# A change to a kernel

A Trainium2 kernel in raw Bass for eight cores. Each change is traced through the code before it is run; then its result is given, and at the end why.

## The inputs

From the reference program:

~~~python
D_MODEL = 1024
BATCH = 8
SEQ = 2048
DEPTH = 2
CTX_LEN = 256
GRID_W = 64
INNER = D_MODEL
HEAD_DIM = 64
A_WIDTH = INNER // 2
B_WIDTH = INNER - A_WIDTH
B_HEADS = B_WIDTH // HEAD_DIM
B_KV_HEADS = B_HEADS // 4
KV_WIDTH = B_KV_HEADS * HEAD_DIM
CONV_WIDTH = 31
Q_BLOCK = 128
ROPE_THETA = 10000.0
C_WIDTH = INNER // 2
C_GROUPS = 4
C_GROUP_DIM = C_WIDTH // C_GROUPS
D_WIDTH = INNER - C_WIDTH
D_HEADS = D_WIDTH // HEAD_DIM
NA_ROWS = 8
NA_COLS = 16
EPS = 1e-6
NEG_INF = -1e30
N_AB = (DEPTH + 1) // 2
N_CD = DEPTH // 2
AB_Q_OFF = 2 * A_WIDTH
AB_K_OFF = AB_Q_OFF + B_WIDTH
AB_V_OFF = AB_K_OFF + KV_WIDTH
AB_Z_OFF = AB_V_OFF + KV_WIDTH
AB_IN = AB_Z_OFF + INNER
CD_Q_OFF = C_WIDTH
CD_K_OFF = CD_Q_OFF + D_WIDTH
CD_V_OFF = CD_K_OFF + D_WIDTH
CD_Z_OFF = CD_V_OFF + D_WIDTH
CD_IN = CD_Z_OFF + INNER
def setup_inputs(seed: int = 0) -> dict:
    key = jax.random.key(seed)
    ks = iter(jax.random.split(key, 32))
    nrm = lambda shape, s: jax.random.normal(next(ks), shape, jnp.float32) * s
    gain = lambda shape: 1.0 + nrm(shape, 0.05)
    return {
        "x": nrm((BATCH, SEQ, D_MODEL), 1.0),
        "c": nrm((BATCH, D_MODEL), 1.0),
        "ctx": nrm((BATCH, CTX_LEN, D_MODEL), 1.0),
        "c_ctx": nrm((D_MODEL,), 1.0),
        "ab_w_ada": nrm((N_AB, D_MODEL, 3 * D_MODEL), 0.5 * D_MODEL ** -0.5),
        "ab_b_ada": nrm((N_AB, 3 * D_MODEL), 0.01),
        "ab_norm_g": gain((N_AB, D_MODEL)),
        "ab_w_in": nrm((N_AB, D_MODEL, AB_IN), D_MODEL ** -0.5),
        "ab_conv_w": nrm((N_AB, CONV_WIDTH, A_WIDTH), CONV_WIDTH ** -0.5),
        "ab_conv_b": nrm((N_AB, A_WIDTH), 0.01),
        "ab_ln_g": gain((N_AB, A_WIDTH)),
        "ab_ln_b": nrm((N_AB, A_WIDTH), 0.01),
        "ab_q_norm_g": gain((N_AB, HEAD_DIM)),
        "ab_k_norm_g": gain((N_AB, HEAD_DIM)),
        "ab_w_out": nrm((N_AB, INNER, D_MODEL), INNER ** -0.5),
        "cd_w_ada": nrm((N_CD, D_MODEL, 3 * D_MODEL), 0.5 * D_MODEL ** -0.5),
        "cd_b_ada": nrm((N_CD, 3 * D_MODEL), 0.01),
        "cd_norm_g": gain((N_CD, D_MODEL)),
        "cd_w_in": nrm((N_CD, D_MODEL, CD_IN), D_MODEL ** -0.5),
        "cd_w_fourier": nrm((N_CD, C_GROUPS, C_GROUP_DIM, C_GROUP_DIM), C_GROUP_DIM ** -0.5),
        "cd_rpb": nrm((N_CD, D_HEADS, 2 * NA_ROWS - 1, 2 * NA_COLS - 1), 0.1),
        "cd_w_out": nrm((N_CD, INNER, D_MODEL), INNER ** -0.5),
        "final_norm_g": gain((D_MODEL,)),
    }
~~~

## The kernel

This version passes the check below. Parts that the changes do not touch are left out, as marked.

~~~python
import numpy as np
from contextlib import ExitStack
import ml_dtypes
import concourse.bass as bass
import concourse.mybir as mybir
from concourse.bass_utils import run_bass_kernel_spmd
F32 = mybir.dt.float32
BF16 = mybir.dt.bfloat16
AF = mybir.ActivationFunctionType
ALU = mybir.AluOpType
AX = mybir.AxisListType
D = 1024
S = 2048
LC = 256
T = S + LC
NT = 18
NTL = 16
KC = 8
# ... lines 19 to 21 left out
NEG = -30000.0
# ... lines 23 to 31 left out
    def alloc(self, free_shape, dtype):
        n = int(np.prod(free_shape))
        sz = 4 if dtype == F32 else 2
        self.off = (self.off + 63) // 64 * 64
        nb = n * sz
        assert self.off + nb <= self.n, (self.off, nb, self.n)
        v = self.t[:, self.off // 2:(self.off + nb) // 2]
        self.off += nb
        if dtype == F32:
            v = v.bitcast(F32)
        if len(free_shape) == 2:
            v = v.rearrange("p (a b) -> p a b", a=free_shape[0])
        elif len(free_shape) == 3:
            v = v.rearrange("p (a b c) -> p a b c", a=free_shape[0], b=free_shape[1])
        return v
class Own:
    def __init__(self, sem):
        self.sem = sem
# ... lines 50 to 94 left out
def build():
    nc = bass.Bass("TRN2", target_bir_lowering=False)
    stack = ExitStack()
    def din(name, shape, dt=F32):
        return nc.dram_tensor(name, list(shape), dt, kind="ExternalInput").ap()
    def sb(name, shape, dt):
        return stack.enter_context(nc.sbuf_tensor(name, list(shape), dt))
    def sem(name):
        return stack.enter_context(nc.semaphore(name))
    plist, na_packs = na_patterns()
    NP = len(plist)
    x = din("x", [S, D])
    ctx = din("ctx", [LC, D])
# ... lines 108 to 112 left out
    w_ada_d = [din("w_ada0", [D, 3072]), din("w_ada1", [D, 3072])]
    ada0_rows_d = din("ada0_rows", [3, D])
    rows_b_d = din("rows_b", [8, 2, 512])
    rows_g_d = din("rows_g", [2, 2, 512])
    w_in_d = [din("w_in0", [D, AB_IN]), din("w_in1", [D, CD_IN])]
    w_out_d = [din("w_out0", [D, D]), din("w_out1", [D, D])]
# ... lines 119 to 124 left out
    fg_d = din("final_g", [D])
    xs1 = nc.dram_tensor("xs1", [S, D], F32, kind="Internal").ap()
    ada_rows = nc.dram_tensor("ada_rows", [2, 4 * D], F32, kind="Internal").ap()
    out_d = nc.dram_tensor("out", [S, D], F32, kind="ExternalOutput").ap()
# ... lines 129 to 132 left out
    GATE = sb("GATE", [128, 2, D], F32)
    XTB = sb("XTB", [128, 2 * D], F32)
    XT = [XTB[:, 0:D], XTB[:, D:2 * D]]
    VT = sb("VT", [128, NV], F32)
    NJUNK = sb("NJUNK", [128, D], BF16)
# ... lines 138 to 144 left out
    BLKM = sb("BLKM", [128, 128], BF16)
    EPSC = sb("EPSC", [128, 1], F32)
    SS = sb("SS", [128, NT], F32)
    MSQ = sb("MSQ", [128, NT], F32)
    RS = sb("RS", [128, NT], F32)
    SC32 = sb("SC32", [128, 16], F32)
    CCSC = sb("CCSC", [128, 256], BF16)
    WC = sb("WC", [128, 4, 128], BF16)
    AR_BYTES = 88 * 1024
    ARt = sb("ARENA", [128, AR_BYTES // 2], BF16)
    AR = Arena(ARt, AR_BYTES)
    PSt = [stack.enter_context(nc.psum_tensor(f"PS{i}", [128, 1024], F32)) for i in range(4)]
    def bank(i):
        return PSt[i // 2][:, (i % 2) * 512:(i % 2 + 1) * 512]
    def bankb(i):
        return bank(i).bitcast(BF16)
    s_bar = sem("phase_ends")
    o_act, o_dve, o_pool = Own(sem("act_own")), Own(sem("dve_own")), Own(sem("pool_own"))
    d_w0, d_w1 = sem("w0_landed"), sem("w1_landed")
    W0_LOADS = ['conv', 'z0', 'na_v', 'out1']
    W1_LOADS = ['q0', 'four', 'out1']
    w0_at = {n: 16 * (i + 1) for i, n in enumerate(W0_LOADS)}
    w1_at = {n: 16 * (i + 1) for i, n in enumerate(W1_LOADS)}
    phase_no = {}
    def phase_end(e, name):
        k = phase_no.get(name, 0) + 1
        phase_no[name] = k
        e.drain().then_inc(s_bar, 1)
        e.wait_ge(s_bar, 5 * k)
    def wload(pool, Wt, s, src, c0, n, d0=0):
        pool.dma_start(out=Wt[:, :, d0:d0 + n],
                       in_=src.rearrange("(k q) n -> q k n", q=128)[:, :, c0:c0 + n]).then_inc(s, 16)
    d_id, d_vl, d_cw4, d_c16 = sem("ident_landed"), sem("vecs_landed"), sem("convw_landed"), sem("ccsc_wc_landed")
    su_pe, su_dve, su_act, su_pool = sem("setup_pe"), sem("setup_dve"), sem("setup_act"), sem("setup_pool")
    AR.reset()
    COS = AR.alloc([T], F32)
    SIN = AR.alloc([T], F32)
    KT = AR.alloc([T], BF16)
    VA0 = AR.alloc([NT, 192], BF16)
    a_qt = AR.off
    QT = AR.alloc([4, T], BF16)
    a_glu = AR.off
    GLB = AR.alloc([4, 2352], BF16)
    a_temps = AR.off
    AR.off = a_qt
    ROWS32 = AR.alloc([3, D], F32)
    VL = AR.alloc([128], F32)
    AR.off = a_temps
    XEXTRA = [AR.alloc([D], F32), AR.alloc([D], F32)]
    AR.off = a_temps + 14 * 1024
    GBC = AR.alloc([D], F32)
    YTf = YT[:].rearrange("p c t -> p (c t)")
    SLOT = [YTf[:, 4096 * i:4096 * (i + 1)].rearrange("p (k n) -> p k n", k=KC) for i in range(4)]
    SCR = YTf[:, 16384:18432].rearrange("p (a b) -> p a b", a=16)
    HB0 = [YTf[:, 0:1024], YTf[:, 1024:2048]]
    S0X = YTf[:, 2048:4096].bitcast(F32)
    A0X = YTf[:, 12288:14336].bitcast(F32)
    GROW = YTf[:, 14336:15360].bitcast(F32)
    SCRW = YTf[:, 15360:16384].rearrange("p (k r w) -> p k r w", k=KC, w=2)
    ROWT = YTf[:, 16384:17408].bitcast(F32)
    BROW = YTf[:, 17408:18432].bitcast(F32)
    XS2 = [YTf[:, 8192:10240].bitcast(F32), YTf[:, 10240:12288].bitcast(F32)]
    A0 = [GATE[:, 0, :], A0X]
# ... lines 208 to 214 stand in the diff
    nm_sq, nm_ms, nm_rs, nm_t, nm_hb = sem("norm_squares"), sem("norm_meansq"), sem("norm_rstd"), sem("norm_scaled"), sem("norm_h")
    nm_tr, nm_ev = sem("norm_transposed"), sem("ht_written")
    ar_pe, ar_b, ar_t, ar_st = sem("row_products"), sem("row_bias_landed"), sem("rows_done"), sem("rows_stored")
    xt_at, xt_count = {}, [0, 0, 0, 0]
# ... lines 219 to 226 stand in the diff
    def xsrc(l, t):
        if l == 0:
            return x[t * 128:(t + 1) * 128, :] if t < NTL else ctx[(t - NTL) * 128:(t - NTL + 1) * 128, :]
        return xs1[t * 128:(t + 1) * 128, :]
    def xn0(t):
        if t % 4 < 2:
            return XT[t % 4]
        return XEXTRA[t - 2] if t < 4 else XS2[t % 4 - 2]
    def wsel(t):
        return 0 if t < NTL else 1
    def sp_x0(sp, t):
        if t in (6, 7):
            sp.wait_ge(ad_pe, 8)
        elif t >= 4:
            sp.wait_ge(nm_hb, t - 3)
        sp.dma_start(out=xn0(t), in_=xsrc(0, t)).then_inc(d_x[xslot('norm0', t)], 16)
    def act_square0(act, t):
        act.wait_ge(d_x[xslot('norm0', t)], xt_at['norm0', t])
        if t > 0:
            act.wait_ge(nm_sq, t)
        if t >= 10 and t % 4 == 2:
            act.wait_ge(px_out, 5 * ((t - 6) // 4 - 1) + 3)
        act.activation(NJUNK[:], xn0(t), AF.Square, accum_out=SS[:, t:t + 1]).then_inc(nm_sq, 1)
    def act_ht(act, n, t):
        act.wait_ge(nm_tr, n + 1)
        bk = 5 if n < NT else 7
        act.activation(HT[:, :, t * 128:(t + 1) * 128], bankb(bk).rearrange("p (k q) -> p k q", k=KC), AF.Copy).then_inc(nm_ev, 1)
    def pool_rstd(pool, n, t):
        pool.wait_ge(nm_sq, n + 1)
        pool.tensor_scalar(MSQ[:, t:t + 1], SS[:, t:t + 1], 1.0 / D, EPS, op0=ALU.mult, op1=ALU.add).then_inc(nm_ms, 1)
        pool.wait_ge(nm_ms, n + 1)
        pool.tensor_tensor(RS[:, t:t + 1], MSQ[:, t:t + 1], NHB[:, 0:1], op=ALU.pow).then_inc(nm_rs, 1)
    def dve_modulate0(dve, t):
        dve.wait_ge(nm_rs, t + 1)
        if t == 0:
            dve.wait_ge(ad_s, 6)
        dve.scalar_tensor_tensor(xn0(t), xn0(t), RS[:, t:t + 1], A0[wsel(t)], op0=ALU.mult, op1=ALU.mult).then_inc(nm_t, 1)
        dve.wait_ge(nm_t, t + 1)
        if t >= 2:
            dve.wait_ge(nm_tr, t - 1)
        if t >= 8 and t % 4 == 0:
            dve.wait_ge(px_out, 5 * (t // 4 - 1))
        dve.tensor_tensor(HB0[t % 2], xn0(t), S0[wsel(t)], op=ALU.add).then_inc(nm_hb, 1)
    def pe_transpose0(pe, t):
        pe.wait_ge(nm_hb, t + 1)
        if t > 0:
            pe.wait_ge(nm_ev, t)
        for k in range(KC):
            m = pe.transpose(bankb(5)[:, k * 128:(k + 1) * 128], HB0[t % 2][:, k * 128:(k + 1) * 128], identb[:])
        m.then_inc(nm_tr, 1)
    def sp_setup(sp):
        sp.dma_start(out=ident32[:], in_=ident_d).then_inc(d_id, 16)
        sp.dma_start(out=VL[0:NV, :], in_=vecs).then_inc(d_vl, 16)
        sp.dma_start(out=ROWS32[0:1], in_=ada0_rows_d.rearrange("(o r) n -> o r n", o=1)).then_inc(d_rw, 16)
        for t in range(4):
            sp_x0(sp, t)
        sp.dma_start(out=MASK32[:], in_=mask32_d).then_inc(d_cw4, 16)
        sp.dma_start(out=W4T[:], in_=conv_w4_d).then_inc(d_cw4, 16)
# ... lines 285 to 291 stand in the diff
        wload(pool, W1, d_w1, w_in_d[0], 1024, 512)
        for c0, c1 in ((0, 15), (2063, 2078), (2334, 2352)):
            pool.memset(GLB[:, :, c0:c1], 0.0).then_inc(cv_z, 1)
        pool.memset(VA0, 1.0).then_inc(cv_z, 1)
        for t in range(4):
            pool_rstd(pool, t, t)
        pool_row_load(pool, 0)
        pool_rstd(pool, 4, 4)
        pool_rstd(pool, 5, 5)
        pool.dma_start(out=CCSC[:], in_=ccsc_d).then_inc(d_c16, 16)
        pool.dma_start(out=WC[:], in_=w_four_d.rearrange("g m e -> m g e")).then_inc(d_c16, 16)
    def pe_setup(pe):
        pe.wait_ge(d_id, 16)
        pe.wait_ge(d_vl, 16)
        pe.transpose(bank(0)[:, 0:NV], VL[0:NV, :], ident32[0:NV, 0:NV]).then_inc(su_pe, 1)
        pe.wait_ge(d_rw, 16)
        pe.wait_ge(su_dve, 1)
        for half in range(2):
            m = pe.matmul(bank(6 + half), ONE32[0:1, :], ROWS32[0:1, 2, half * 512:(half + 1) * 512], start=True, stop=True)
        m.then_inc(ad_g, 1)
        pe.wait_ge(su_dve, 5)
        for blk, w in ((0, 0), (0, 1), (1, 0), (1, 1), (2, 0), (3, 0), (2, 1), (3, 1)):
            if (blk, w) == (2, 1):
# ... lines 315 to 321 stand in the diff
        pe.wait_ge(ad_s, 6)
        for t in range(4):
            pe_transpose0(pe, t)
    def dve_setup(dve):
        dve.memset(ONE32[:], 1.0).then_inc(su_dve, 1)
        dve.memset(ONESM[:], 1.0 / 512.0)
        dve.memset(EPSC[:], EPS)
        o_dve(dve.memset(BLKM[0:64, 64:128], 0.0))
        dve.memset(BLKM[64:128, 0:64], 0.0)
        dve.memset(BLKM[0:64, 0:64], 1.0 / 64.0)
        dve.memset(BLKM[64:128, 64:128], 1.0 / 64.0).then_inc(su_dve, 1)
        dve.wait_ge(d_id, 16)
        dve.tensor_copy(identb[:], ident32[:]).then_inc(su_dve, 1)
        dve.wait_ge(su_pe, 1)
        dve.tensor_copy(VT[:], bank(0)[:, 0:NV]).then_inc(su_dve, 1)
        dve.wait_ge(su_act, 1)
        dve.tensor_copy(SCR, SC32[:, 0:16].unsqueeze(2).broadcast_to([128, 16, 128])).then_inc(su_dve, 1)
        def scale(w, half):
            dve.wait_ge(ad_pe, 5 + half + 2 * w)
            sl = slice(half * 512, (half + 1) * 512)
            dve.scalar_tensor_tensor(A0[w][:, sl], bank(2 + half + 4 * w), 1.0, GBC[:, sl], op0=ALU.add, op1=ALU.mult).then_inc(ad_a, 1)
        dve.wait_ge(ad_s, 2)
        scale(0, 0)
        scale(0, 1)
        dve.wait_ge(ad_a, 2)
        for t in range(3):
            dve_modulate0(dve, t)
        scale(1, 0)
        scale(1, 1)
        dve.tensor_copy(SCRW, SC32[:, 0:16].rearrange("p (w k) -> p k w", w=2).unsqueeze(2).broadcast_to([128, 8, 64, 2])).then_inc(ad_w, 1)
        dve_modulate0(dve, 3)
    def act_setup(act):
        act.preload_act_table_set('silu_and_others')
        act.wait_ge(su_dve, 4)
        act.activation(SC32[:], VT[:, 0:16], AF.Silu).then_inc(su_act, 1)
        def shift(w, half):
            act.wait_ge(ad_pe, 1 + 2 * half + w)
            act.activation(S0[w][:, half * 512:(half + 1) * 512], bank(half + 4 * w), AF.Copy).then_inc(ad_s, 1)
        act.wait_ge(ad_g, 1)
        for half in range(2):
            act.activation(GBC[:, half * 512:(half + 1) * 512], bank(6 + half), AF.Copy).then_inc(ad_s, 1)
        for t in range(4):
            act_square0(act, t)
            if t == 1:
                shift(0, 0)
                shift(1, 0)
        shift(0, 1)
        shift(1, 1)
        for t in range(4):
            if t >= 2:
                act_square0(act, t + 2)
            act_ht(act, t, t)
    def pool_row_load(pool, r):
        if r == 0:
            pool.wait_ge(ad_pe, 8)
        else:
            pool.wait_ge(ar_pe, r)
        l, c0 = (0, 2048 + 512 * r) if r < 2 else (1, 512 * (r - 2))
        pool.dma_start(out=SLOT[1], in_=w_ada_d[l].rearrange("(k q) n -> q k n", q=128)[:, :, c0:c0 + 512]).then_inc(d_ar, 16)
    def sp_row_bias(sp, r):
        if r == 0:
            sp.wait_ge(ad_pe, 8)
        else:
            sp.wait_ge(ar_t, ROW_T[r - 1])
        sp.dma_start(out=BROW[0:2, :], in_=rows_b_d[r]).then_inc(ar_b, 16)
# ... lines 387 to 390 left out
        sp.dma_start(out=ada_rows[:, r * 512:(r + 1) * 512], in_=ROWT[0:2, :]).then_inc(ar_st, 16)
    ROW_T = [1, 2, 3, 4, 6, 8, 9, 10]
    ROW_B = [16, 32, 48, 64, 96, 128, 144, 160]
    def pe_row(pe, r):
# ... lines 395 to 400 left out
        for k in range(KC):
            m = pe.matmul(bank(7), SCRW[:, k].rearrange("p r w -> p (r w)"), SLOT[1][:, k, :], start=(k == 0), stop=(k == KC - 1))
        m.then_inc(ar_pe, 1)
    def dve_row(dve, r):
# ... lines 405 to 408 left out
        dve.tensor_tensor(ROWT[0:2, :], bank(7)[0:2, :], BROW[0:2, :], op=ALU.add).then_inc(ar_t, 1)
        if r in (4, 5):
            dve.wait_ge(ar_t, ROW_T[r] - 1)
            dve.scalar_tensor_tensor(ROWT[0:2, :], ROWT[0:2, :], 1.0, GROW[0:2, :], op0=ALU.add, op1=ALU.mult).then_inc(ar_t, 1)
# ... lines 413 to 419 left out
    AR.off = a_temps
# ... lines 421 to 426 left out
    UQ = [SIGs[0], SIGs[1], NJUNK[:].bitcast(F32), T1s[0], T1s[1]]
# ... lines 428 to 430 left out
    AR.off = a_temps
# ... lines 432 to 438 left out
    def pool_l0(pool):
        for b in range(5):
            for t in range(4 * b + 6, min(4 * b + 10, NT)):
                pool_rstd(pool, t, t)
# ... lines 443 to 459 left out
        sp.dma_start(out=COS, in_=rope_d[0]).then_inc(d_rope, 16)
        sp.dma_start(out=SIN, in_=rope_d[1]).then_inc(d_rope, 16)
# ... lines 462 to 541 left out
    def act_l0(act):
        def from_x(q):
# ... lines 544 to 547 left out
            act.activation(SQs[q % 2][:, 0:n], bank(2 + q % 2)[:, 0:n], AF.Square).then_inc(px_sq, 1)
            if q % 5 < 2:
                act.wait_ge(cv_glu, 4 * (q // 5) + 3 + q % 5)
            elif q % 5 == 2:
                act.wait_ge(nm_sq, min(4 * (q // 5) + 10, NT))
# ... lines 553 to 566 left out
        for b, (b0, bn) in enumerate(BLOCKS):
            act.preload_act_table_set('sigmoid_and_others')
            for cc in range(4):
# ... lines 570 to 579 left out
                if cc >= 1 and t - 1 < NT:
                    act_ht(act, t - 1, t - 1)
                if cc == 3 and t < NT:
                    act_ht(act, t, t)
# ... lines 584 to 595 left out
    def dve_l0(dve):
        dve.wait_ge(cv_z, 3)
        def turn(q):
# ... lines 599 to 607 left out
            dve.tensor_tensor(U, U, COS[:, b0:b0 + bn], op=ALU.mult).then_inc(px_c, 1)
            dve.tensor_tensor(XS, XS, SIN[:, b0:b0 + bn], op=ALU.mult).then_inc(px_sin, 1)
        def finish(q):
# ... lines 611 to 614 left out
            k = o_dve(dve.tensor_tensor(U, U, XS, op=ALU.add))
# ... lines 616 to 618 left out
            dve.tensor_tensor(out, U, RRQ[q % 3][:, 0:bn], op=ALU.mult).then_inc(px_out, 1)
        for b, (b0, bn) in enumerate(BLOCKS):
            pos = 15 + b0 if b0 < S else 2078
            for cc in range(4):
# ... lines 623 to 627 left out
                dve.tensor_tensor(GLB[:, cc, pos:pos + bn], bank(VBANK[n % 2])[:, 0:bn], SIGs[n % 2][:, 0:bn], op=ALU.mult).then_inc(cv_glu, 1)
# ... lines 629 to 638 left out
        dve.tensor_tensor(WQ, MASK32[:].unsqueeze(1).broadcast_to([128, 128, 32]), W4.unsqueeze(2).broadcast_to([128, 128, 32]),
                          op=ALU.mult).then_inc(cv_wq, 1)
    at_s, at_e, at_v, at_d, at_r, at_y = (sem("scores_done"), sem("exp_done"), sem("values_done"), sem("denominators"), sem("recips"),
                                          sem("y_written"))
    AR.off = 0
    PTs = [AR.alloc([2, 512], BF16) for _ in range(4)]
    DEN = AR.alloc([512], F32)
    UNITS = []
    for b in range(4):
        UNITS += [(b, 0), (b, 1), (4, b), (b, 2), (b, 3)]
    STEPS0 = []
    for u, (b, p) in enumerate(UNITS):
# ... lines 651 to 663 left out
    def pe_attn(pe):
# ... lines 665 to 678 left out
        def values(n):
# ... lines 680 to 682 left out
            if first and u >= 2:
                pe.wait_ge(at_y, u - 1)
# ... lines 685 to 692 left out
            m.then_inc(at_v, 1)
        def taps(i, r):
            cc, hf, b = TAPJOBS[i]
            p0, pn = OUTB[b]
            p0 -= HALVES[hf][0]
            if i == 0 and r == 0:
                pe.wait_ge(cv_wq, 1)
            if r == 0:
                pe.wait_ge(cv_x4[hf], 256 * (cc + 1))
                if i >= 1:
                    pe.wait_ge(cv_out, i)
            for j in range(2 * r, 2 * r + 2):
                for g in range(4):
                    m = pe.matmul(bank(7)[32 * g:32 * (g + 1), 0:pn], WQ[:, cc * 32 + g * 8 + j, :],
                                  X4s[hf][:, g, p0 + 4 * j:p0 + 4 * j + pn], start=(j == 0), stop=(j == 7))
            if r == 3:
                m.then_inc(cv_tap, 1)
        for n in range(3):
            scores(n)
        for n in range(1, len(STEPS0), 2):
            if n + 2 < len(STEPS0):
                scores(n + 2)
            values(n - 1)
            values(n)
            if n + 3 < len(STEPS0):
                scores(n + 3)
            for i in (n - 1, n):
                if i in tap_part:
                    taps(*tap_part[i])
    assert len(STEPS0) % 2 == 0
    def act_attn(act):
        act.preload_act_table_set('natural_log_exp_and_others')
        for n, (u, b, p, kt, first, last) in enumerate(STEPS0):
            qn = BLOCKS[b][1]
            act.wait_ge(at_s, n + 1)
            if n >= 4:
                act.wait_ge(at_v, n - 3)
            act.activation(PTs[n % 4][:, :, 0:qn], PSt[n % 2][:, :].rearrange("p (a n) -> p a n", a=2)[:, :, 0:qn],
                           AF.Exp, scale=0.125).then_inc(at_e, 1)
    def dve_attn(dve):
        def divide(u):
            b, p = UNITS[u]
            q0, qn = BLOCKS[b]
            dve.wait_ge(at_v, unit_end[u])
            if u > 0:
                dve.wait_ge(at_y, u)
            dve.tensor_copy(DEN[:, 0:qn], bank(6)[:, 0:qn]).then_inc(at_d, 1)
            dve.wait_ge(at_d, u + 1)
            dve.reciprocal(DEN[:, 0:qn], DEN[:, 0:qn]).then_inc(at_r, 1)
            dve.wait_ge(at_r, u + 1)
            dve.tensor_tensor(YT[:, 4 + p, q0:q0 + qn], bank(4 + u % 2)[:, 0:qn], DEN[:, 0:qn], op=ALU.mult).then_inc(at_y, 1)
        def tap_out(i):
            cc, hf, b = TAPJOBS[i]
            b0, bn = BLOCKS[b]
            dve.wait_ge(cv_tap, i + 1)
            dve.tensor_scalar(YT[:, cc, b0:b0 + bn], bank(7)[:, 0:bn], VT[:, V_CB + cc:V_CB + cc + 1], None, op0=ALU.add).then_inc(cv_out, 1)
        ends = {n: u for u, n in unit_end.items()}
        for n in range(1, len(STEPS0) + 1):
            if n in ends:
                divide(ends[n])
            if n - 1 in tap_at:
                tap_out(tap_at[n - 1])
    ln_sq, ln_mean, ln_var, ln_m2, ln_mn = sem("ln_squares"), sem("ln_mean"), sem("ln_meansq"), sem("ln_m2"), sem("ln_mn")
# ... lines 756 to 766 stand in the diff
    MNs = [AR.alloc([512], F32), AR.alloc([512], F32)]
    LT1 = [AR.alloc([512], F32), AR.alloc([512], F32)]
    HB1a = AR.alloc([D], BF16)
    LSQa = AR.alloc([4, 512], BF16)
    assert AR.off <= a_glu
    AR.off = a_glu
    WO = AR.alloc([KC, D], BF16)
    M2 = AR.alloc([512], F32)
    assert AR.off <= a_temps
    AR.off = a_temps
    A1 = AR.alloc([2, D], F32)
    S1 = AR.alloc([2, D], F32)
    LSQ = [LSQa, AR.alloc([4, 512], BF16)]
    HB1 = [HB1a, AR.alloc([D], BF16), HB1c]
    AR.off = 0
    d_wo, d_fz, d_g1 = sem("w_out0_landed"), sem("four_z_weights_landed"), sem("gate1_landed")
    def sp_out0(sp):
        sp.wait_ge(cv_tap, 20)
        sp.wait_ge(ar_st, 128)
        for w in range(2):
# ... lines 787 to 816 stand in the diff
            if b > 0:
                pe.wait_ge(ln_mn, b)
            else:
                pe.wait_ge(at_e, len(STEPS0))
                pe.wait_ge(cv_out, 20)
            for cc in range(4):
                m = pe.matmul(bank(0)[:, 0:bn], ONESM[:], YT[:, cc, b0:b0 + bn], start=(cc == 0), stop=(cc == 3))
            m.then_inc(ln_mean, 1)
            pe.wait_ge(ln_sq, b + 1)
            if b > 0:
                pe.wait_ge(ln_ve, b)
            for cc in range(4):
                m = pe.matmul(bank(1)[:, 0:bn], ONESM[:], LSQ[b % 2][:, cc, 0:bn], start=(cc == 0), stop=(cc == 3))
            m.then_inc(ln_var, 1)
        def gate(b, c):
            b0, bn = BLOCKS[b]
            u = 8 * b + 2 * (c % 4) + c // 4
            if u >= 2:
                pe.wait_ge(lz_act, u - 1)
            for k in range(KC):
                m = pe.matmul(bank(2 + u % 2)[:, 0:bn], W0[:, k, c * 128:(c + 1) * 128], HT[:, k, b0:b0 + bn],
                              start=(k == 0), stop=(k == KC - 1))
            m.then_inc(lz_pe, 1)
        def project(t):
            b = t // 4
            if t == 4 * b:
                pe.wait_ge(lp_y, 4 * (b + 1))
                pe.wait_ge(lb_y, 4 * (b + 1))
            if t == 0:
                pe.wait_ge(d_wo, 16)
                pe.wait_ge(at_y, len(UNITS))
            for half in range(2):
                u = 2 * t + half
                if u >= 3:
                    pe.wait_ge(lo_t, u - 2)
                for k in range(KC):
                    m = pe.matmul(bank(4 + u % 3), YT[:, k, t * 128:(t + 1) * 128], WO[:, k, half * 512:(half + 1) * 512],
                                  start=(k == 0), stop=(k == KC - 1))
                m.then_inc(lo_pe, 1)
        def turn(t):
            pe.wait_ge(nm_hb, NT + t + 1)
            pe.wait_ge(nm_ev, NT + t)
            for k in range(KC):
                m = pe.transpose(bankb(7)[:, k * 128:(k + 1) * 128], HB1[t % 3][:, k * 128:(k + 1) * 128], identb[:])
            m.then_inc(nm_tr, 1)
        stats(0)
        pe.wait_ge(d_w0, w0_at['z0'])
        for b in range(5):
            for j in range(4):
                gate(b, j)
                gate(b, 4 + j)
                t = 4 * (b - 1) + j
                if t >= 3:
                    turn(t - 3)
                if t >= 0:
                    project(t)
                if j == 1 and b + 1 < 5:
                    stats(b + 1)
        for t in (16, 17):
            turn(t - 3)
            project(t)
        for t in (15, 16, 17):
            turn(t)
    def act_out0(act):
        def squares(b):
            b0, bn = BLOCKS[b]
            if b >= 2:
                act.wait_ge(ln_var, b - 1)
            for cc in range(4):
                i = act.activation(LSQ[b % 2][:, cc, 0:bn], YT[:, cc, b0:b0 + bn], AF.Square)
            i.then_inc(ln_sq, 1)
        def stats(b):
            b0, bn = BLOCKS[b]
            act.wait_ge(ln_mean, b + 1)
            if b >= 1:
                act.wait_ge(ln_ve, b)
            act.activation(M2[:, 0:bn], bank(0)[:, 0:bn], AF.Square).then_inc(ln_m2, 1)
            if b >= 2:
                act.wait_ge(lp_y, 4 * (b - 1))
            act.activation(MNs[b % 2][:, 0:bn], bank(0)[:, 0:bn], AF.Copy).then_inc(ln_mn, 1)
            act.preload_act_table_set('natural_log_exp_and_others')
            act.wait_ge(ln_ve, b + 1)
            act.activation(VEs[b % 2][:, 0:bn], VEs[b % 2][:, 0:bn], AF.Ln).then_inc(ln_lg, 1)
            act.wait_ge(ln_lg, b + 1)
            act.activation(VEs[b % 2][:, 0:bn], VEs[b % 2][:, 0:bn], AF.Exp, scale=-0.5).then_inc(ln_r, 1)
        def gate(b, c):
            b0, bn = BLOCKS[b]
            w = 4 * b + c
            act.wait_ge(lz_pe, 2 * w + 1)
            if w >= 2:
                act.wait_ge(lp_y, w - 1)
                act.wait_ge(lb_y, w - 1)
            act.activation(LSZ[w % 2][:, 0:bn], bank(2)[:, 0:bn], AF.Silu).then_inc(lz_act, 1)
            act.wait_ge(lp_t, w + 1)
            act.activation(LT1[w % 2][:, 0:bn], LT1[w % 2][:, 0:bn], AF.Silu, scale=VT[:, V_LNG + c:V_LNG + c + 1],
                           bias=VT[:, V_LNB + c:V_LNB + c + 1]).then_inc(lp_si, 1)
# ... lines 913 to 921 stand in the diff
        for b in range(5):
            act.preload_act_table_set('silu_and_others')
            for j in range(4):
                t = 4 * (b - 1) + j
# ... lines 926 to 935 stand in the diff
            square1(t - 1)
            act_ht(act, NT + t - 3, t - 3)
        square1(17)
        for t in (15, 16, 17):
            act_ht(act, NT + t, t)
    def dve_out0(dve):
        def stats(b):
            b0, bn = BLOCKS[b]
            dve.wait_ge(ln_var, b + 1)
            dve.wait_ge(ln_m2, b + 1)
            if b >= 2:
                dve.wait_ge(lp_y, 4 * (b - 1))
            dve.scalar_tensor_tensor(VEs[b % 2][:, 0:bn], bank(1)[:, 0:bn], EPS, M2[:, 0:bn], op0=ALU.add, op1=ALU.subtract).then_inc(ln_ve, 1)
        def centre(b, c):
            b0, bn = BLOCKS[b]
            w = 4 * b + c
            if w >= 2:
                dve.wait_ge(lp_y, w - 1)
            if c == 0:
                dve.wait_ge(ln_mn, b + 1)
                dve.wait_ge(ln_r, b + 1)
            dve.tensor_tensor(LT1[w % 2][:, 0:bn], YT[:, c, b0:b0 + bn], MNs[b % 2][:, 0:bn], op=ALU.subtract).then_inc(lp_c, 1)
            dve.wait_ge(lp_c, w + 1)
            dve.tensor_tensor(LT1[w % 2][:, 0:bn], LT1[w % 2][:, 0:bn], VEs[b % 2][:, 0:bn], op=ALU.mult).then_inc(lp_t, 1)
        def gate(b, c):
            b0, bn = BLOCKS[b]
            w = 4 * b + c
            dve.wait_ge(lz_act, 2 * w + 2)
# ... lines 964 to 990 stand in the diff
        centre(0, 0)
        for b in range(5):
            for j in range(4):
                t = 4 * (b - 1) + j
                if j < 3:
# ... lines 996 to 1011 stand in the diff
                                                    sem("out_meansq"), sem("out_rstd"), sem("out_scaled"))
    AR.reset()
    XN = [AR.alloc([D], F32) for _ in range(4)]
    OTMP = AR.alloc([D], F32)
    FG = AR.alloc([D], F32)
    OJUNK = AR.alloc([D], BF16)
    XT3 = [XT[0], XT[1], AR.alloc([D], F32)]
    def sp_out1(sp):
        sp.dma_start(out=FG, in_=fg_d.partition_broadcast(128)).then_inc(d_fg, 16)
        def xload(t):
            if t >= 3:
                sp.wait_ge(po_xn, 2 * (t - 2))
            sp.dma_start(out=XT3[t % 3], in_=xsrc(1, t)).then_inc(d_x[t % 3], 16)
        def store(t):
            sp.wait_ge(po_y, t + 1)
            sp.dma_start(out=out_d[t * 128:(t + 1) * 128, :], in_=XN[t % 4]).then_inc(d_st[t % 4], 16)
        xload(0)
        for t in range(NTL):
            if t + 1 < NTL:
                xload(t + 1)
            if t > 1:
                store(t - 2)
        store(NTL - 2)
        store(NTL - 1)
# ... lines 1036 to 1042 stand in the diff
            pool.tensor_tensor(RS[:, t:t + 1], MSQ[:, t:t + 1], NHB[:, 0:1], op=ALU.pow).then_inc(po_rs, 1)
    def pe_out1(pe):
        pe.wait_ge(d_w0, w0_at['out1'])
        pe.wait_ge(d_w1, w1_at['out1'])
        for t in range(NTL):
            for half in range(2):
                if t >= 2:
                    pe.wait_ge(po_t, 2 * (t - 2) + half + 1)
                for k in range(KC):
                    m = pe.matmul(bank(2 * (t % 2) + half), YT[:, k, t * 128:(t + 1) * 128], W1[:, k, 0:512] if half == 0 else W0[:, k, 512:1024],
                                  start=(k == 0), stop=(k == KC - 1))
                m.then_inc(po_pe, 1)
    def dve_out1(dve):
        def tail(t):
            dve.wait_ge(po_sq, t + 1)
            dve.tensor_scalar(MSQ[:, t:t + 1], SS[:, t:t + 1], 1.0 / D, EPS, op0=ALU.mult, op1=ALU.add).then_inc(po_ms, 1)
            dve.wait_ge(po_rs, t + 1)
            if t == 0:
                dve.wait_ge(d_fg, 16)
            dve.scalar_tensor_tensor(XN[t % 4], XN[t % 4], RS[:, t:t + 1], FG, op0=ALU.mult, op1=ALU.mult).then_inc(po_y, 1)
        dve.wait_ge(d_g1, 16)
        for t in range(NTL):
            dve.wait_ge(d_x[t % 3], xt_at['out1', t])
            if t >= 4:
                dve.wait_ge(d_st[t % 4], st_before(t, t % 4))
            for half in range(2):
                u = 2 * t + half
                sl = slice(half * 512, (half + 1) * 512)
                dve.wait_ge(po_pe, u + 1)
                dve.tensor_tensor(OTMP[:, sl], bank(2 * (t % 2) + half), GATE[:, 0, sl], op=ALU.mult).then_inc(po_t, 1)
                dve.wait_ge(po_t, u + 1)
                dve.tensor_tensor(XN[t % 4][:, sl], OTMP[:, sl], XT3[t % 3][:, sl], op=ALU.add).then_inc(po_xn, 1)
            if t > 1:
                tail(t - 2)
        tail(NTL - 2)
        tail(NTL - 1)
    def act_out1(act):
        for t in range(NTL):
            act.wait_ge(po_xn, 2 * (t + 1))
            if t > 0:
                act.wait_ge(po_sq, t)
            act.activation(OJUNK, XN[t % 4], AF.Square, accum_out=SS[:, t:t + 1]).then_inc(po_sq, 1)
    d_tab = sem("dft_tables_landed")
    fg_pe, fg_act = sem("four_mix_products"), sem("four_mix_copied")
    ff_pe, ff_act, ff_l1, ff_l2 = sem("f_projected"), sem("f_copied"), sem("f_folded_once"), sem("f_folded")
    f0_pe, f0_act, fs_pe, fs_act = sem("f0_projected"), sem("f0_copied"), sem("nyq_pe"), sem("nyq_copied")
    fd_pe, fd_p, fd_q = sem("dft_done"), sem("dft_p_copied"), sem("dft_q_copied")
    ff_rev = sem("ht_reversed")
    fw_pe, fy, fz_pe, fz_act, fq_z = sem("four_w"), sem("four_y"), sem("four_z"), sem("four_silu"), sem("four_zeroed")
    AR.reset()
    TAB = AR.alloc([4, 4, 512], BF16)
    SGN = AR.alloc([2, 512], BF16)
    FN = AR.alloc([4], BF16)
    FO = AR.alloc([4, 4, 512], BF16)
    F0 = AR.alloc([512], BF16)
    FCs = [AR.alloc([2, 512], F32), AR.alloc([2, 512], F32)]
    FLs = [AR.alloc([4, 512], F32), AR.alloc([4, 512], F32)]
    MIXA = AR.alloc([512], BF16)
    MIXB = AR.alloc([512], BF16)
    MIXN = AR.alloc([512], BF16)
    PB = [AR.alloc([513], BF16), AR.alloc([512], BF16)]
    QB4 = [AR.alloc([513], BF16), AR.alloc([512], BF16)]
    PN = AR.alloc([4], BF16)
    SZF = [AR.alloc([S], F32), AR.alloc([S], F32)]
# ... lines 1107 to 1113 left out
    def sp_four(sp):
        sp.dma_start(out=GATE[:, 0, :], in_=ada_rows[0, 3072:4096].partition_broadcast(128)).then_inc(d_g1, 16)
        sp.dma_start(out=TAB, in_=dft_d.rearrange("p (a l n) -> p a l n", a=4, l=4)).then_inc(d_tab, 16)
        sp.dma_start(out=SGN[0:2], in_=sgn_d.rearrange("p (a n) -> p a n", a=2)).then_inc(d_tab, 16)
        sp.dma_start(out=FN, in_=nyq_d).then_inc(d_tab, 16)
# ... lines 1119 to 1199 left out
        act.activation(MIXN, bank(1), AF.Copy, scale=-1.0).then_inc(fg_act, 1)
# ... lines 1201 to 1230 left out
    def dve_four(dve):
        for a, c0 in ((0, 2047), (1, 1023)):
            dve.tensor_copy(HTR[:, :, a, :], HT[:, :, c0:c0 - 512:-1]).then_inc(ff_rev, 1)
        for lt in range(4):
# ... lines 1235 to 1238 left out
            for i in range(2):
                dve.wait_ge(ff_act, 2 * lt + i + 1)
                dve.wait_ge(ff_pe, 4 * lt + 2 + i + 1)
                dve.tensor_tensor(FL[:, 2 * i, :], FC[:, i, :], bank(b0 + 1 + i), op=ALU.add).then_inc(ff_l1, 1)
                dve.tensor_tensor(FL[:, 2 * i + 1, :], FC[:, i, :], bank(b0 + 1 + i), op=ALU.subtract).then_inc(ff_l1, 1)
            dve.wait_ge(ff_l1, 4 * lt + 4)
            dve.tensor_tensor(FO[:, 0, lt, :], FL[:, 0, :], FL[:, 2, :], op=ALU.add).then_inc(ff_l2, 1)
            dve.tensor_tensor(FO[:, 1, lt, :], FL[:, 0, :], FL[:, 2, :], op=ALU.subtract).then_inc(ff_l2, 1)
            dve.tensor_tensor(FO[:, 2, lt, :], FL[:, 1, :], FL[:, 3, :], op=ALU.add).then_inc(ff_l2, 1)
            dve.tensor_tensor(FO[:, 3, lt, :], FL[:, 1, :], FL[:, 3, :], op=ALU.subtract).then_inc(ff_l2, 1)
        def gate(v):
# ... lines 1250 to 1253 left out
            dve.tensor_tensor(YT[:, g, par:1024:2], bank(4), SZ[:, par:1024:2], op=ALU.mult).then_inc(fy, 1)
            hi, lo = (2046, 1022) if par == 0 else (2047, 1023)
            dve.wait_ge(fw_pe, 2 * v + 2)
            dve.tensor_tensor(YT[:, g, hi:lo:-2], bank(5), SZ[:, hi:lo:-2], op=ALU.mult).then_inc(fy, 1)
# ... lines 1258 to 1267 left out
    d_nw = [sem(f"na_weights{hg}_landed") for hg in range(4)]
# ... lines 1269 to 1455 left out
    def dve_na(dve):
# ... lines 1457 to 1461 left out
        def from_fill(f):
            kind, hg, b = FILLS[f]
            t0, tn = BLOCKS[b]
            if kind == 'q':
# ... lines 1466 to 1468 left out
                dve.tensor_scalar(QBs[hg % 2][:, t0:t0 + tn], bank(6 + f % 2)[:, 0:tn], 0.125, None, op0=ALU.mult).then_inc(nq_d, 1)
            elif kind == 'z':
# ... lines 1471 to 1473 left out
                dve.scalar_tensor_tensor(NSZ[(nth_of(f) - 1) % 2], NTH, 1.0, bank(6 + f % 2), op0=ALU.add, op1=ALU.mult).then_inc(nz_d, 1)
# ... lines 1475 to 1481 left out
        def finish(u):
# ... lines 1483 to 1486 left out
            dve.tensor_tensor(NSZ[u % 2], NSZ[u % 2], ND, op=ALU.mult).then_inc(no_g, 1)
            dve.wait_ge(no_g, u + 1)
            dve.tensor_tensor(YT[:, 4 + hg, G * 512:(G + 1) * 512], NO, NSZ[u % 2], op=ALU.mult).then_inc(no_n, 1)
        for f in range(9):
            from_fill(f)
        for n, (hg, G, p, pack) in enumerate(STEPS):
            if n % PER_HG == 2:
                dve.wait_ge(nb_ex, hg + 1)
            if p >= 2:
                dve.wait_ge(ne_a, n + 1)
                EB = EBGs[hg % 2].rearrange("p h a q -> p h (a q)")
                for (j, i0, ni, s0, o) in pack:
                    m = dve.tensor_tensor(PT[n % 3][:, :, o * 128:(o + ni) * 128], PT[n % 3][:, :, o * 128:(o + ni) * 128],
                                          EB[:, :, s0 * 128:(s0 + ni) * 128], op=ALU.mult)
# ... lines 1501 to 1569 left out
def _consts():
# ... lines 1571 to 1585 left out
    for trig in range(2):
        for par in range(2):
            k = 2 * np.arange(512)[None, :] + par
            ph = ((l * k) % S).astype(np.float64) * (2 * np.pi / S)
            m = w * (np.sin(ph) if trig else np.cos(ph))
# ... lines 1591 to 1601 left out
def _bm_tables(rpb, plist):
# ... lines 1603 to 1609 left out
    for pi, key in enumerate(plist):
        n = 0
        for qr in range(2):
            for kr in range(2):
# ... lines 1614 to 1617 left out
                for h in range(8):
                    blk = rpb[h, dr][dc]
                    blk = np.where(col_ok, blk, np.float32(NEG))
                    bm[kr * 64:(kr + 1) * 64, h, pi, qr * 64:(qr + 1) * 64] = blk.T
# ... lines 1622 to 1626 left out
def kernel(x, c, ctx, c_ctx, ab_w_ada, ab_b_ada, ab_norm_g, ab_w_in, ab_conv_w, ab_conv_b,
# ... lines 1628 to 1639 left out
    shared = {
# ... lines 1641 to 1643 left out
        "ada0_rows": np.concatenate([f(ab_b_ada)[0, 0:2048].reshape(2, D), f(ab_norm_g)[0].reshape(1, D)], 0),
# ... lines 1645 to 1669 left out
~~~

## The check

Each version is built for the chip and then run in the instruction-level simulator with its race detector on. The run must end, and the outputs must be finite and agree with the reference within bounds. A version can fail by a data race, a semaphore race, a deadlock, NaN or inf, wrong values, a read of memory that it has not written, or a refusal by the build. The simulator fills memory that was never written with NaN and refuses most reads of bytes that still belong to an earlier tile.

## Change 1, to the kernel above

~~~diff
--- before.py
+++ after.py
@@ -208,7 +208,7 @@
     S0 = [GATE[:, 1, :], S0X]
     d_x = [sem(f"xt{i}_landed") for i in range(4)]
     d_st = [sem(f"store{i}") for i in range(4)]
-    d_ss = [sem(f"shift_scale{i}_landed") for i in range(4)]
+    d_pl = [sem(f"pool_slot{i}_landed") for i in range(4)]
     d_rw, d_ar, d_cg = sem("rows32_landed"), sem("ada_slot_landed"), sem("conv_gate_weights_landed")
     ad_w = sem("row_conditioning")
     ad_pe, ad_s, ad_a, ad_g = sem("ada0_products"), sem("ada0_shift_out"), sem("ada0_scale_out"), sem("ada0_gain")
@@ -219,8 +219,8 @@
     def xslot(ph, t):
         if ph == 'norm0':
             return t % 4
-        return t % 4 if ph == 'out0' else t % 3
-    for ph, n in (('norm0', NT), ('out0', NT), ('out1', NTL)):
+        return t % 3
+    for ph, n in (('norm0', NT), ('out1', NTL)):
         for t in range(n):
             xt_count[xslot(ph, t)] += 16
             xt_at[ph, t] = xt_count[xslot(ph, t)]
@@ -285,7 +285,7 @@
     def pool_setup(pool):
         pool.memset(NHB[:], -0.5).then_inc(su_pool, 1)
         for i in range(4):
-            pool.dma_start(out=SLOT[i], in_=w_ada_d[0].rearrange("(k q) n -> q k n", q=128)[:, :, i * 512:(i + 1) * 512]).then_inc(d_ss[i], 16)
+            pool.dma_start(out=SLOT[i], in_=w_ada_d[0].rearrange("(k q) n -> q k n", q=128)[:, :, i * 512:(i + 1) * 512]).then_inc(d_pl[i], 16)
         wload(pool, W0, d_cg, w_in_d[0], 512, 512, 512)
         wload(pool, W0, d_w0, w_in_d[0], 0, 512)
         pool.dma_start(out=WKV, in_=w_in_d[0].rearrange("(k q) n -> q k n", q=128)[:, :, 1536:1792]).then_inc(d_kv, 16)
@@ -315,7 +315,7 @@
                 pe.wait_ge(ad_s, 2)
             pe.matmul(bank(blk + 4 * w), ONE32[0:1, :], ROWS32[0:1, blk // 2, (blk % 2) * 512:(blk % 2 + 1) * 512], start=True, stop=False)
             if w == 0:
-                pe.wait_ge(d_ss[blk], 16)
+                pe.wait_ge(d_pl[blk], 16)
             for k in range(KC):
                 m = pe.matmul(bank(blk + 4 * w), SCR[:, w * 8 + k, :], SLOT[blk][:, k, :], start=False, stop=(k == KC - 1))
             m.then_inc(ad_pe, 1)
@@ -756,11 +756,11 @@
     ln_ve, ln_lg, ln_r = sem("ln_var"), sem("ln_log"), sem("ln_rstd")
     lz_pe, lz_act, lp_c, lp_t, lp_si, lp_y, lb_y = (sem("lz_projected"), sem("lz_silu"), sem("ln_centred"), sem("ln_scaled"), sem("ln_silu"),
                                                     sem("ln_out"), sem("attn_gated"))
-    lo_pe, lo_t, lo_x, d_bc = sem("l0_out_projected"), sem("l0_out_gated"), sem("l0_out_xn"), sem("ada_broadcast")
+    lo_pe, lo_t, d_bc = sem("l0_out_projected"), sem("l0_out_gated"), sem("ada_broadcast")
     AR.off = 0
-    LXN = [AR.alloc([D], F32), AR.alloc([D], F32)]
+    LXN = [AR.alloc([D], F32), AR.alloc([D], F32)] + XT
     LSZ = [AR.alloc([512], F32), AR.alloc([512], F32)]
-    XB = [XT[0], XT[1], AR.alloc([D], F32), AR.alloc([D], F32)]
+    MT = [AR.alloc([D], F32), AR.alloc([D], F32)]
     HB1c = AR.alloc([D], BF16)
     BSZ = [AR.alloc([512], F32), AR.alloc([512], F32)]
     VEs = [AR.alloc([512], F32), AR.alloc([512], F32)]
@@ -787,30 +787,24 @@
             sp.dma_start(out=S1[:, w, :], in_=ada_rows[w, 1024:2048].partition_broadcast(128)).then_inc(d_bc, 16)
             sp.dma_start(out=A1[:, w, :], in_=ada_rows[w, 2048:3072].partition_broadcast(128)).then_inc(d_bc, 16)
             sp.dma_start(out=GATE[:, w, :], in_=ada_rows[w, 0:1024].partition_broadcast(128)).then_inc(d_bc, 16)
-        def load(t):
-            if t >= 4:
-                sp.wait_ge(nm_hb, NT + t - 3)
-            sp.dma_start(out=XB[t % 4], in_=xsrc(0, t)).then_inc(d_x[t % 4], 16)
-        load(0)
-        load(1)
-        sp.wait_ge(at_y, len(UNITS))
-        load(2)
-        load(3)
         for t in range(NTL):
-            sp.wait_ge(lo_x, 2 * (t + 1))
-            sp.dma_start(out=xs1[t * 128:(t + 1) * 128, :], in_=LXN[t % 2]).then_inc(d_st[t % 2], 16)
-            if 3 <= t < NT - 1:
-                load(t + 1)
-        load(17)
-        sp.wait_ge(d_st[0], 16 * 8)
-        sp.wait_ge(d_st[1], 16 * 8)
+            sp.wait_ge(d_pl[t % 4], added(t))
+            sp.dma_start(out=xs1[t * 128:(t + 1) * 128, :], in_=LXN[t % 4]).then_inc(d_st[t % 4], 16)
+        for i in range(4):
+            sp.wait_ge(d_st[i], 16 * 4)
+    def added(t):
+        return 16 + 16 * (t // 4 + 1)
     def pool_out0(pool):
         for t in range(NT):
+            pool.wait_ge(lo_t, 2 * (t + 1))
+            pool.dma_start(out=LXN[t % 4], in_=xsrc(0, t), accum_op=ALU.add).then_inc(d_pl[t % 4], 16)
             if t == 16:
                 pool.wait_ge(lz_pe, 40)
                 wload(pool, W0, d_fz, w_in_d[1], 2048, 512, 512)
                 wload(pool, W0, d_w0, w_in_d[1], 1536, 512)
-            pool_rstd(pool, NT + t, t)
+            if t >= 1:
+                pool_rstd(pool, NT + t - 1, t - 1)
+        pool_rstd(pool, NT + 17, 17)
     def pe_out0(pe):
         def stats(b):
             b0, bn = BLOCKS[b]
@@ -913,9 +907,9 @@
             act.wait_ge(lz_pe, 2 * w + 2)
             act.activation(BSZ[w % 2][:, 0:bn], bank(3)[:, 0:bn], AF.Silu).then_inc(lz_act, 1)
         def square1(t):
-            act.wait_ge(lo_x, 2 * (t + 1))
+            act.wait_ge(d_pl[t % 4], added(t))
             act.wait_ge(nm_sq, NT + t)
-            act.activation(NJUNK[:], LXN[t % 2], AF.Square, accum_out=SS[:, t:t + 1]).then_inc(nm_sq, 1)
+            act.activation(NJUNK[:], LXN[t % 4], AF.Square, accum_out=SS[:, t:t + 1]).then_inc(nm_sq, 1)
         act.wait_ge(cv_out, 20)
         squares(0)
         stats(0)
@@ -926,10 +920,10 @@
                 gate(b, j)
                 if j == 0 and b + 1 < 5:
                     squares(b + 1)
+                if t >= 3:
+                    act_ht(act, NT + t - 3, t - 3)
                 if t >= 1:
                     square1(t - 1)
-                if t >= 3:
-                    act_ht(act, NT + t - 3, t - 3)
                 if j == 3 and b + 1 < 5:
                     stats(b + 1)
         for t in (16, 17):
@@ -964,27 +958,25 @@
             dve.tensor_tensor(YT[:, 4 + c, b0:b0 + bn], YT[:, 4 + c, b0:b0 + bn], BSZ[w % 2][:, 0:bn], op=ALU.mult).then_inc(lb_y, 1)
             dve.wait_ge(lp_si, w + 1)
             dve.tensor_tensor(YT[:, c, b0:b0 + bn], LT1[w % 2][:, 0:bn], LSZ[w % 2][:, 0:bn], op=ALU.mult).then_inc(lp_y, 1)
-        def residual(t):
-            dve.wait_ge(d_x[t % 4], xt_at['out0', t])
-            if t >= 2:
-                dve.wait_ge(nm_t, NT + t - 1)
-                dve.wait_ge(nm_sq, NT + t - 1)
-                dve.wait_ge(d_st[t % 2], 16 * min(t // 2, 8))
+        def gated(t):
+            if t >= 4:
+                dve.wait_ge(nm_t, NT + t - 3)
+                dve.wait_ge(nm_sq, NT + t - 3)
+                dve.wait_ge(d_st[t % 4], 16 * (t // 4))
             for half in range(2):
                 u = 2 * t + half
                 sl = slice(half * 512, (half + 1) * 512)
                 dve.wait_ge(lo_pe, u + 1)
-                dve.tensor_tensor(LXN[t % 2][:, sl], bank(4 + u % 3), GATE[:, wsel(t), sl], op=ALU.mult).then_inc(lo_t, 1)
-                dve.wait_ge(lo_t, u + 1)
-                dve.tensor_tensor(LXN[t % 2][:, sl], LXN[t % 2][:, sl], XB[t % 4][:, sl], op=ALU.add).then_inc(lo_x, 1)
+                dve.tensor_tensor(LXN[t % 4][:, sl], bank(4 + u % 3), GATE[:, wsel(t), sl], op=ALU.mult).then_inc(lo_t, 1)
         def modulate1(t):
             dve.wait_ge(nm_rs, NT + t + 1)
-            dve.wait_ge(lo_x, 2 * t + 2)
-            dve.scalar_tensor_tensor(XB[t % 4], LXN[t % 2], RS[:, t:t + 1], A1[:, wsel(t), :], op0=ALU.mult, op1=ALU.mult).then_inc(nm_t, 1)
+            if t >= 2:
+                dve.wait_ge(nm_hb, NT + t - 1)
+            dve.scalar_tensor_tensor(MT[t % 2], LXN[t % 4], RS[:, t:t + 1], A1[:, wsel(t), :], op0=ALU.mult, op1=ALU.mult).then_inc(nm_t, 1)
             dve.wait_ge(nm_t, NT + t + 1)
             if t >= 3:
                 dve.wait_ge(nm_tr, NT + t - 2)
-            dve.tensor_tensor(HB1[t % 3], XB[t % 4], S1[:, wsel(t), :], op=ALU.add).then_inc(nm_hb, 1)
+            dve.tensor_tensor(HB1[t % 3], MT[t % 2], S1[:, wsel(t), :], op=ALU.add).then_inc(nm_hb, 1)
         dve.wait_ge(at_y, len(UNITS))
         dve.wait_ge(d_bc, 96)
         stats(0)
@@ -996,16 +988,17 @@
                     centre(b, j + 1)
                 gate(b, j)
                 if t >= 0:
-                    residual(t)
+                    gated(t)
                 if j == 2 and b + 1 < 5:
                     stats(b + 1)
-                if t >= 1:
-                    modulate1(t - 1)
+                if t >= 2:
+                    modulate1(t - 2)
                 if j == 3 and b + 1 < 5:
                     centre(b + 1, 0)
         for t in (16, 17):
-            residual(t)
-            modulate1(t - 1)
+            gated(t)
+            modulate1(t - 2)
+        modulate1(16)
         modulate1(17)
     d_fg = sem("fg_landed")
     po_pe, po_t, po_xn, po_sq, po_ms, po_rs, po_y = (sem("out_projected"), sem("out_gated"), sem("out_xn"), sem("out_squares"),
@@ -1036,7 +1029,7 @@
         for i in range(4):
             sp.wait_ge(d_st[i], st_before(NTL, i))
     def st_before(t, i):
-        return 16 * ((8 if i < 2 else 0) + len([u for u in range(t) if u % 4 == i]))
+        return 16 * (4 + len([u for u in range(t) if u % 4 == i]))
     def pool_out1(pool):
         for t in range(NTL):
             pool.wait_ge(po_ms, t + 1)
~~~

### Trace

1. The diff, hunk by hunk.
 a. `d_ss` becomes `d_pl`, four semaphores.
 b. `xslot` and `xt_at` lose the 'out0' loads.
 c. `pool_setup` increments `d_pl[i]` for the four SLOT loads.
 d. `pe_setup` waits on `d_pl[blk]`.
 e. `lo_x` goes. `LXN` grows to four, the last two being `XT`. `XB` goes and `MT` (two fp32 tiles) takes its arena place.
 f. SP no longer loads x in out0, and it stores from `LXN[t % 4]`. Pool adds x into `LXN[t % 4]` by an accumulating DMA and runs `pool_rstd` one tile late.
 g. `square1` waits on `d_pl` and reads `LXN[t % 4]`.
 h. ACT's `act_ht` moves before `square1`.
 i. DVE: `residual` becomes `gated`. `modulate1` writes `MT`.
 j. DVE calls `modulate1(t - 2)` instead of `modulate1(t - 1)`.
 k. `st_before` uses a base of 4 stores per slot.

2. Semaphore names and counts. Each `d_pl[i]` gets 16 from setup, and PE waits for that 16 at w == 0 for every blk 0 to 3. `added(t)` is 16 + 16*(t // 4 + 1): t=0 gives 32, t=5 gives 48, t=17 gives 96. Slot 1 sees t=1,5,9,13,17, so 16 + 5*16 = 96 agrees. Only Pool's DMAs increment it, and one is in flight per slot, since `gated(t)` for t>=4 waits for `square1(t-4)`. `added` is defined after `sp_out0` but in the enclosing function, so it resolves when called.

3. `d_st`: 16 tiles over 4 slots give 4 stores each, 64. SP waits `16 * 4`, and `st_before` starts at 16*4. `gated(4)` waits `d_st[0]` at 16, the store of tile 0; `gated(16)` waits for 64, the store of tile 12. `d_x` now goes from norm0 (80, 80, 64, 64) straight into out1 on slots 0 to 2, and the only loads removed are those removed from the count. Consistent.

4. Legality and space. The accumulating DMA is issued from `pool`; the Trainium skill's DMA page ties accumulation to SWDGE, the GpSimd queue. Source and destination are both fp32, so no cast is mixed in. In the arena, `MT` has the same two 4096-byte pieces that `XB[2]` and `XB[3]` had, in the same position, so later offsets do not move.

5. Is `LXN[2]` = `XT[0]` free when DVE first writes it at `gated(2)`? DVE has finished its own norm0 work and waited `at_y` for all units. Its own `tap_out` calls waited `cv_tap` to 20, the level at which SP formerly loaded into XT. No open reader appears in the printed lines.

6. Is the accumulate ordered with its neighbours? DVE increments `lo_t` on each half; Pool waits `lo_t` at 2*(t+1) before issuing. SP's store and ACT's square wait for `added(t)`, the full count. DVE's `modulate1` waits `nm_rs` NT+t+1, which Pool raises after `nm_sq`, which ACT raises after the landing. The chain holds.

7. `MT[t % 2]` is rewritten at tile t after `nm_hb` NT+t-1, which is tile t-2's add reading it: for t=2 that is NT+1, `modulate1(0)`. Correct.

8. Now the order of the three queues, since calls moved. Does the later `modulate1` still precede what waits for it? Block b=0 has t<0: DVE at j=2 calls `stats(1)`, waiting `ln_m2` at 2. ACT reaches `stats(1)` at b=0, j=3, after `gate(0, 3)`. That gate needs `lp_t` 4 from `centre(0, 3)`, which DVE issued at j=2 before its `stats`. No `act_ht` or `modulate1` occurs there, so this trip finishes.

9. Block b=1. DVE: j=0 is t=0, `gated(0)`; j=1 is t=1, `gated(1)`; neither modulates, since `if t >= 2`. At j=2, t=2: `centre(1, 3)`, `gate(1, 2)`, `gated(2)`, then `stats(2)`, then `modulate1(0)`. `stats(2)` begins with `dve.wait_ge(ln_var, b + 1)` and `dve.wait_ge(ln_m2, b + 1)`, both at 3.

10. Who gives `ln_m2` its third increment? Only ACT's `stats`: first `stats(0)` before the loop, then `stats(1)` at b=0 j=3, then `stats(2)` at b=1 j=3. In that last trip t=3, and ACT's order is `gate(1, 3)`, `act_ht(act, NT + 0, 0)`, `square1(2)`, `stats(2)`. So `ln_m2` = 3 comes after `act_ht` for tile 0.

11. What does that `act_ht` need? `act.wait_ge(nm_tr, n + 1)` with n = NT = 18, so `nm_tr` 19. Norm0 supplied 18. The nineteenth is PE's `turn(0)`, issued in b=1, j=3 (t=3). `turn(0)` starts with `pe.wait_ge(nm_hb, NT + t + 1)`, again 19. Norm0 supplied 18; the nineteenth is the second operation of `modulate1(0)` on DVE.

12. `modulate1(0)` stands behind `stats(2)` on DVE. The Trainium skill's TensorE page gives the ACT and DVE queues as strict FIFO, and a wait holds what follows it on its engine's stream. So DVE waits for ACT's `stats(2)`, ACT waits for PE's `turn(0)`, PE waits for `modulate1(0)`, and DVE cannot reach that. The circle is closed.

13. Could another increment open it? `nm_hb` is raised only by `dve_modulate0` and `modulate1` in the printed lines, `ln_m2` only by ACT's `stats`. The before-version ran `modulate1(0)` at j=1 (t=1), ahead of `stats(2)`, so the same `act_ht` in front of ACT's `stats(2)` was then satisfied. The new offset of 2 puts it on the far side of the wait. The swap of `act_ht` and `square1` plays no part: both precede `stats` either way.

14. The PE, ACT and DVE loops of this phase are printed in full for these calls. Counts, slots and the accumulating DMA hold up, and nothing printed fails earlier. The circle in the second block depends on no timing. The forecast is a stop with DVE at `ln_m2` 3, ACT at `nm_tr` 19 and PE at `nm_hb` 19.

Verdict before the run: it deadlocks (chance of passing: 3 in 100).

### Result

The version deadlocked.

~~~text
DeadlockException: Deadlock detected!
simulate(): machine quiescent with 5 timeline(s) still parked — deadlock:
  Core 0: PE waits for DVE, DVE waits for ACT, ACT waits for PE.
  Core 0: PE is stuck at I-4865 (EventSemaphore, just before kernel.py:854): norm_h (Sem138) is 18 and must be >= 19. DVE I-11165 (TensorTensor, kernel.py:979) would add 1, but comes 6 instructions after I-11159, where DVE is stuck; 17 more instructions would add to it.
  Core 0: DVE is stuck at I-11159 (EventSemaphore, just before kernel.py:942): ln_m2 (Sem178) is 2 and must be >= 3. ACT I-9507 (Activation, kernel.py:887) would add 1, but comes 7 instructions after I-9500, where ACT is stuck; 2 more instructions would add to it.
  Core 0: ACT is stuck at I-9500 (EventSemaphore, just before kernel.py:253): norm_transposed (Sem139) is 18 and must be >= 19. PE I-4874 (Matmult, kernel.py:854) would add 1, but comes 9 instructions after I-4865, where PE is stuck; 17 more instructions would add to it.
  Core 0: PL is stuck at I-12430 (EventSemaphore, just before kernel.py:800): l0_out_gated (Sem191) is 6 and must be >= 8. DVE I-11171 (TensorTensor, kernel.py:970) would add 1, but comes 12 instructions after I-11159, where DVE is stuck; 29 more instructions would add to it.
  Core 0: SP is stuck at I-270 (EventSemaphore, just before kernel.py:792): pool_slot3_landed (Sem125) is 16 and must be >= 32. PL I-12431 (DMACopy, kernel.py:800) would add 16, but comes 1 instruction after I-12430, where PL is stuck; 3 more instructions would add to it.
~~~

## Trying a fix

Steps 9 to 12 found this circle: DVE stuck at `ln_m2` 3 inside `stats(2)`, ACT at `nm_tr` 19, PE at `nm_hb` 19. Pool at `lo_t` 8 and SP at `d_pl[3]` 32 only follow DVE. `modulate1(t - 2)` has to run before `stats(b + 1)`; that keeps the two-tile lag.

~~~diff
--- before.py
+++ after.py
@@ -990,8 +990,8 @@
                 if t >= 0:
                     gated(t)
+                if t >= 2:
+                    modulate1(t - 2)
                 if j == 2 and b + 1 < 5:
                     stats(b + 1)
-                if t >= 2:
-                    modulate1(t - 2)
                 if j == 3 and b + 1 < 5:
                     centre(b + 1, 0)
~~~

`modulate1(0)` needs `square1(0)`, which ACT issues at j = 1, and Pool's rstd behind `gated(1)`; neither needs `stats(2)`. Blocks 2 and 3 repeat this with tiles 4 and 8, and the tail has no `stats`. No count or address changes. The remaining risk is a fault that the stop hid, such as a left-out reader of `XT` or a race around the accumulating DMA; the printed waits cover both. Chance of passing: 88 in 100.

The patched version passed the check.

The run confirms that the order of the two calls was the whole stop; the patched version was not run on a chip. The patch cures the fault and keeps every part of the change. DVE's `stats(b + 1)` now waits behind `modulate1(t - 2)`. ACT could instead call `stats(b + 1)` before `act_ht`, which was not run. "the printed waits cover both" is too strong: they cannot cover a left-out reader of `XT`.

## Why change 1 failed

The rule comes from the code and the message: each engine runs its stream in order, and a wait holds all that follows it, so a call that raises a semaphore must not stand behind a wait that needs it through other engines.

In the kernel before the change, `modulate1(t - 1)` at j=1 issued tile 0 ahead of `stats(2)`, which protected the same wait. A chip would hang too, since the circle depends on no timing; not run on a chip.

The trace in hindsight. The forecast was right, and steps 9 to 12 decided it. Step 13 also holds: the old offset kept tile 0 ahead of the wait, and the swap on ACT plays no part.

Step 5 rested on the printed waits alone and could not see readers of `XT` in the left-out lines; the pass of the patched version shows no fault there in the simulator. That pass also settles, for the simulator, the accumulate chain of step 6, the `MT` reuse of step 7 and the counts of steps 2 and 3.

To carry over. When a call is delayed by a tile on one in-order engine, check whether it has crossed a wait in that stream, and follow that wait through the other engines back to what the delayed call signals.
